# Output-projection start-up: PSUM banks of the eight early row blocks and the late blocks that finish them

A Trainium2 kernel in Tile, reviewed for correctness before it was run.

## The reference

~~~python
import jax
import jax.numpy as jnp
from jax import lax
import numpy as np
D_MODEL = 2048
BATCH = 1
SEQ = 512
DEPTH = 1
D_MIX = D_MODEL
D_RWKV = D_MIX // 2
RWKV_HEAD = 64
RWKV_HEADS = D_RWKV // RWKV_HEAD
D_POOL = D_MIX - D_RWKV
POOL_WINDOWS = (2, 4, 8, 16)
N_POOL_GROUPS = len(POOL_WINDOWS)
POOL_GROUP = D_POOL // N_POOL_GROUPS
DECAY_LORA = max(32, int(round(1.8 * D_RWKV ** 0.5 / 32)) * 32)
AAA_LORA = max(32, int(round(1.8 * D_RWKV ** 0.5 / 32)) * 32)
GATE_LORA = max(32, int(round(0.6 * D_RWKV ** 0.8 / 32)) * 32)
RWKV_SPLITS = (D_RWKV, 2 * D_RWKV, 3 * D_RWKV, 3 * D_RWKV + DECAY_LORA, 3 * D_RWKV + DECAY_LORA + AAA_LORA)
N_RWKV_COLS = 3 * D_RWKV + DECAY_LORA + AAA_LORA + GATE_LORA
D_IN = N_RWKV_COLS + D_POOL
D_FF = ((8 * D_MODEL // 3 + 255) // 256) * 256
CONV_WIDTH = 3
N_MOD = 6
RMS_EPS = 1e-6
GN_EPS = 64e-5
L2_EPS = 1e-12
kernel_name = 'hymba_rwkv7_pool_convffn_adaln'
def _rmsnorm(x, g):
    xf = x.astype(jnp.float32)
    y = xf * lax.rsqrt(jnp.mean(xf * xf, axis=-1, keepdims=True) + RMS_EPS)
    return (y * g.astype(jnp.float32)).astype(x.dtype)
def _token_shift(z):
    return jnp.pad(z, ((0, 0), (1, 0), (0, 0)))[:, :-1]
def _wkv7_scan(r, w, k, v, a, b):
    B, T, H, N = r.shape
    def step(S, inp):
        r_t, w_t, k_t, v_t, a_t, b_t = inp
        sa = jnp.einsum('bhvk,bhk->bhv', S, a_t)
        S = S * w_t[:, :, None, :] + sa[..., None] * b_t[:, :, None, :] + v_t[..., None] * k_t[:, :, None, :]
        y = jnp.einsum('bhvk,bhk->bhv', S, r_t)
        return S, y
    xs = (jnp.moveaxis(r, 1, 0), jnp.moveaxis(w, 1, 0), jnp.moveaxis(k, 1, 0),
          jnp.moveaxis(v, 1, 0), jnp.moveaxis(a, 1, 0), jnp.moveaxis(b, 1, 0))
    S0 = jnp.zeros((B, H, N, N), jnp.float32)
    _, ys = lax.scan(step, S0, xs)
    return jnp.moveaxis(ys, 0, 1)
def _rwkv7_mixer(p, mu, w0, w2, a0, a2, g2, k_k, k_a, r_k, ln_w, ln_b):
    B, T, _ = p.shape
    f32 = jnp.float32
    p = p + mu * (_token_shift(p) - p)
    r, k, v, xw, xa, xg = jnp.split(p, list(RWKV_SPLITS), axis=-1)
    w = -jax.nn.softplus(-(w0 + jnp.tanh(xw) @ w2)) - 0.5
    a = jax.nn.sigmoid(a0 + xa @ a2)
    g = jax.nn.sigmoid(xg) @ g2
    def heads(z):
        return z.reshape(B, T, RWKV_HEADS, RWKV_HEAD)
    kk = heads(k * k_k).astype(f32)
    kk = kk / jnp.maximum(jnp.sqrt(jnp.sum(kk * kk, axis=-1, keepdims=True)), L2_EPS)
    k = k * (1.0 + (a - 1.0) * k_a)
    r_h, k_h, v_h, a_h = heads(r), heads(k), heads(v), heads(a)
    decay = jnp.exp(-jnp.exp(heads(w).astype(f32)))
    y = _wkv7_scan(r_h.astype(f32), decay, k_h.astype(f32), v_h.astype(f32),
                   -kk, kk * a_h.astype(f32))
    mean = jnp.mean(y, axis=-1, keepdims=True)
    var = jnp.mean(jnp.square(y - mean), axis=-1, keepdims=True)
    y = ((y - mean) * lax.rsqrt(var + GN_EPS)).reshape(B, T, D_RWKV)
    y = (y * ln_w.astype(f32) + ln_b.astype(f32)).astype(p.dtype)
    bonus = jnp.sum(r_h * k_h * r_k, axis=-1, keepdims=True) * v_h
    return (y + bonus.reshape(B, T, D_RWKV)) * g
def _pool_mixer(u, pool_w, pool_b, pool_scale):
    B, T, _ = u.shape
    uf = u.astype(jnp.float32).reshape(B, T, N_POOL_GROUPS, POOL_GROUP)
    cs = jnp.cumsum(uf, axis=1)
    pos = jnp.arange(1, T + 1, dtype=jnp.float32)
    outs = []
    for gi, win in enumerate(POOL_WINDOWS):
        c_g = cs[:, :, gi]
        lag = jnp.pad(c_g, ((0, 0), (win, 0), (0, 0)))[:, :T]
        mean = (c_g - lag) / jnp.minimum(pos, win)[None, :, None]
        outs.append(mean - uf[:, :, gi])
    z = jnp.stack(outs, axis=2).astype(u.dtype)
    z = jnp.einsum('btgc,gcd->btgd', z, pool_w) + pool_b
    return z.reshape(B, T, D_POOL) * pool_scale
def _conv_ffn(h, w_up, conv_w, conv_b, w_down):
    T = h.shape[1]
    u = h @ w_up
    up = jnp.pad(u, ((0, 0), (CONV_WIDTH - 1, 0), (0, 0)))
    y = conv_b
    for j in range(CONV_WIDTH):
        y = y + conv_w[j] * up[:, j:j + T]
    val, gate = jnp.split(y, 2, axis=-1)
    return (jax.nn.silu(gate) * val) @ w_down
def setup_inputs(seed: int = 0) -> dict:
    key = jax.random.key(seed)
    ks = jax.random.split(key, 27)
    L = DEPTH
    def nrm(k, shape, scale):
        return jax.random.normal(k, shape, jnp.float32) * scale
    ratio = jnp.arange(D_RWKV, dtype=jnp.float32) / (D_RWKV - 1)
    w0 = (-7.0 + 5.0 * ratio ** 0.85 + 0.5)[None, :] + nrm(ks[5], (L, D_RWKV), 0.1)
    return {
        'x': nrm(ks[0], (BATCH, SEQ, D_MODEL), 1.0),
        'c': nrm(ks[1], (BATCH, D_MODEL), 1.0),
        'w_ada': nrm(ks[2], (L, D_MODEL, N_MOD * D_MODEL), D_MODEL ** -0.5),
        'b_ada': nrm(ks[3], (L, N_MOD * D_MODEL), 0.01),
        'norm1_g': 1.0 + nrm(ks[4], (L, D_MODEL), 0.05),
        'w_in': nrm(ks[6], (L, D_MODEL, D_IN), D_MODEL ** -0.5),
        'mu_shift': jax.random.uniform(ks[7], (L, N_RWKV_COLS), jnp.float32),
        'w0': w0,
        'w2': nrm(ks[8], (L, DECAY_LORA, D_RWKV), 0.5 * DECAY_LORA ** -0.5),
        'a0': nrm(ks[9], (L, D_RWKV), 0.1),
        'a2': nrm(ks[10], (L, AAA_LORA, D_RWKV), AAA_LORA ** -0.5),
        'g2': nrm(ks[11], (L, GATE_LORA, D_RWKV), GATE_LORA ** -0.5),
        'k_k': 0.85 + nrm(ks[12], (L, D_RWKV), 0.05),
        'k_a': 1.0 + nrm(ks[13], (L, D_RWKV), 0.05),
        'r_k': nrm(ks[14], (L, RWKV_HEADS, RWKV_HEAD), 0.1),
        'ln_x_w': 1.0 + nrm(ks[15], (L, D_RWKV), 0.05),
        'ln_x_b': nrm(ks[16], (L, D_RWKV), 0.01),
        'pool_w': nrm(ks[17], (L, N_POOL_GROUPS, POOL_GROUP, POOL_GROUP), POOL_GROUP ** -0.5),
        'pool_b': nrm(ks[18], (L, N_POOL_GROUPS, POOL_GROUP), 0.01),
        'pool_scale': 1.0 + nrm(ks[19], (L, D_POOL), 0.05),
        'w_out': nrm(ks[20], (L, D_MIX, D_MODEL), D_MIX ** -0.5),
        'norm2_g': 1.0 + nrm(ks[21], (L, D_MODEL), 0.05),
        'w_up': nrm(ks[22], (L, D_MODEL, 2 * D_FF), D_MODEL ** -0.5),
        'conv_w': nrm(ks[23], (L, CONV_WIDTH, 2 * D_FF), CONV_WIDTH ** -0.5),
        'conv_b': nrm(ks[24], (L, 2 * D_FF), 0.01),
        'w_down': nrm(ks[25], (L, D_FF, D_MODEL), D_FF ** -0.5),
        'norm_f_g': 1.0 + nrm(ks[26], (D_MODEL,), 0.05),
    }
def reference(x, c, w_ada, b_ada, norm1_g, w_in, mu_shift, w0, w2, a0, a2, g2,
              k_k, k_a, r_k, ln_x_w, ln_x_b, pool_w, pool_b, pool_scale, w_out,
              norm2_g, w_up, conv_w, conv_b, w_down, norm_f_g):
    c_act = jax.nn.silu(c)
    for l in range(DEPTH):
        mod = c_act @ w_ada[l] + b_ada[l]
        sh1, sc1, gt1, sh2, sc2, gt2 = jnp.split(mod[:, None, :], N_MOD, axis=-1)
        h = _rmsnorm(x, norm1_g[l]) * (1.0 + sc1) + sh1
        p = h @ w_in[l]
        y_rwkv = _rwkv7_mixer(p[..., :N_RWKV_COLS], mu_shift[l], w0[l], w2[l], a0[l], a2[l],
                              g2[l], k_k[l], k_a[l], r_k[l], ln_x_w[l], ln_x_b[l])
        y_pool = _pool_mixer(p[..., N_RWKV_COLS:], pool_w[l], pool_b[l], pool_scale[l])
        mix = jnp.concatenate([y_rwkv, y_pool], axis=-1) @ w_out[l]
        x = x + gt1 * mix
        h = _rmsnorm(x, norm2_g[l]) * (1.0 + sc2) + sh2
        x = x + gt2 * _conv_ffn(h, w_up[l], conv_w[l], conv_b[l], w_down[l])
    return _rmsnorm(x, norm_f_g)
_drawn_inputs = setup_inputs
def setup_inputs(seed=0):
    import zlib
    import numpy as np
    out = dict(_drawn_inputs(seed))
    spreads = {}
    factors = {'b_ada': 3.512,
     'w2': 2.745,
     'a0': 5.366,
     'ln_x_w': 4.883,
     'ln_x_b': 46.041,
     'pool_b': 8.0,
     'pool_scale': 2.686,
     'conv_b': 8.0}
    for name, (base, spread) in spreads.items():
        noise = np.random.default_rng([zlib.crc32(name.encode()), seed]).standard_normal(out[name].shape)
        drawn = base * np.exp(spread * noise) if base else spread * noise
        out[name] = jnp.asarray(drawn.astype(out[name].dtype))
    for name, factor in factors.items():
        out[name] = (out[name] * factor).astype(out[name].dtype)
    return out
~~~

## The kernel before

This version deadlocked:

~~~text
DeadlockException: Deadlock detected!
Tile ncw_10314 (needed by I-10315, InstTensorScalarPtr from kernel.py::1474) is waiting for a slot of tag 'ncw' (without tag= or offset=, a tile's tag is its name) of pool 'ea' (bufs=1); all of that tag's slots are held by ngate_7507.
Tile r3_8006 (needed by I-8007, InstDMACopy from kernel.py::1272) is waiting for a slot of tag 'wide' of pool 'rb' (bufs=3); all of that tag's slots are held by r1_7655, r1_7870, r3_7767.
Tile wrow_9124 (needed by I-9126, InstDMACopy from kernel.py::1438) is waiting for a slot of tag 't40' of pool 'ea' (bufs=1); all of that tag's slots are held by ow4_7633.
Tile wquart_10360 (needed by I-10364, InstDMACopy from kernel.py::1597) is waiting for a slot of tag 'x2_0' of pool 'rb' (bufs=1); all of that tag's slots are held by x2_7501.
Tile wquart_10361 (needed by I-10367, InstDMACopy from kernel.py::1600) is waiting for a slot of tag 'x2_2' of pool 'rb' (bufs=1); all of that tag's slots are held by x2_7505.
Tile wquart_10362 (needed by I-10550, InstDMACopy from kernel.py::1597) is waiting for a slot of tag 'x2_1' of pool 'rb' (bufs=1); all of that tag's slots are held by x2_7503.
Tile ow_7841 (needed by I-7842, InstTensorCopy from kernel.py::1214) is waiting for a slot of tag 'w1' of pool 'ea' (bufs=1); all of that tag's slots are held by ow_7693.
Tile wquart_10363 (needed by I-10553, InstDMACopy from kernel.py::1600) is waiting for a slot of tag 'x2_3' of pool 'rb' (bufs=1); all of that tag's slots are held by x2_7735.
[cut]
~~~

Parts that the change does not touch are left out, as marked.

~~~python
from contextlib import ExitStack, nullcontext
import numpy as np
import concourse.bass as bass
import concourse.tile as tile
from concourse import mybir
from concourse._compat import with_exitstack
F32 = mybir.dt.float32
F32R = mybir.dt.float32r
BF16 = mybir.dt.bfloat16
AF = mybir.ActivationFunctionType
ALU = mybir.AluOpType
PSUM = bass.MemoryType.PSUM
P = 128
T = 512
D = 2048
KT = D // P
NF = 44
NP = 8
NC = 4
L = 64
NL = T // L
WC = 512
NWF = 8
NSLOT = 10
LA = 4
NB = 14
NA = 4
WARB = 5
NTILE = 27
PF0 = 5.5
NROW = 5
LEAD = 24
SPAN = 460.0
WARM = 0
VSQ = (2,5)
WHOLE = (0,1,2,3,5,6,8,9,11,12,13)
ADAB = 0.72
Q = float(np.exp(-0.5))
WINS = (2, 4, 8, 16)
COLS = {}
# ... lines 41 to 48 left out
NCOL = _n
WIN_ORDER = ["T0", "T1", "T2", "r0", "k0", "v0", "u6", "u7"]
# ... lines 51 to 53 left out
MIX_ORDER = [14, 15, 10, 11, 12, 13, 0, 1, 2, 3, 4, 5, 6, 7, 8, 9]
@with_exitstack
def block_kernel(ctx, tc, a, out, stop=None, dbg=None):
    nc = tc.nc
    V, S, G, PE = nc.vector, nc.scalar, nc.gpsimd, nc.tensor
    cp = ctx.enter_context(tc.tile_pool(name="const", bufs=1))
    hctx = ExitStack()
    tp = hctx.enter_context(tc.tile_pool(name="tables", bufs=1, side="right"))
    wp = hctx.enter_context(tc.tile_pool(name="wts", bufs=2, side="right"))
    actp = hctx.enter_context(tc.tile_pool(name="act", bufs=1, side="right"))
    p0ctx = ExitStack()
    p0 = p0ctx.enter_context(tc.tile_pool(name="p0", bufs=1))
    crow = p0.tile([P, D], F32, tag="wa", name="crow", bufs=NROW)[0:1, :]
    nc.sync.dma_start(crow, a["c"][0:1, :])
    cmat = cp.tile([P, 2, P], F32, tag="cmat", name="cmat")
    nc.sync.dma_start(cmat, a["cmat"][:, 0:2, :])
    vec = cp.tile([P, NCOL], F32, tag="vec", name="vec")
    nc.sync.dma_start(vec, a["vec"][:, :])
    ident, ones = (cmat[:, i, :] for i in range(2))
    scanm = tp.tile([P, NL, L + 1], F32, tag="scanm", name="scanm")
    nc.gpsimd.memset(scanm, 1.0)
    nc.gpsimd.memset(scanm[:, :, 0:1], 0.0)
    def table(shape, tag, src):
        t = tp.tile(shape, F32, tag=tag, name=tag)
# ... lines 78 to 83 left out
    eps = cp.tile([P, 3], F32, tag="eps", name="eps")
# ... lines 85 to 87 left out
    drv = cp.tile([P, 27 + 8 + 8], F32, tag="drv", name="drv")
# ... lines 89 to 91 left out
    mod = cp.tile([P, 96], F32, tag="mod", name="mod")
    gsc1 = p0.tile([P, KT], F32, tag="gsc1", name="gsc1")
    gsc2 = cp.tile([P, KT], F32, tag="gsc2", name="gsc2")
    bn1 = p0.tile([P, KT], F32, tag="bn1", name="bn1")
    V.scalar_tensor_tensor(bn1, cols("b_ada", 16, 32), 1.0, cols("n1", 0, 16), op0=ALU.add, op1=ALU.mult)
    def load_weights(src, eng=nc.sync):
        raw = wp.tile([P, WC], F32, tag="wraw", name="wraw", bufs=4)
        eng.dma_start(raw, src)
        return raw
    def split_weights(raw, eng=V):
        hi = wp.tile([P, WC], F32R, tag="whi", name="whi", bufs=4)
        S.copy(hi, raw)
        lo = wp.tile([P, WC], F32R, tag="wlo", name="wlo", bufs=4)
        eng.tensor_tensor(lo, raw, hi[:, :].bitcast(F32), op=ALU.subtract)
        return hi, lo
    late = []
    def mm3(ps, wh, wl, xh, xl, start, stop, more=False, hold=False):
        muls = [lambda: PE.matmul(ps, wh, xh, start=start, stop=False, skip_group_check=more),
                lambda: PE.matmul(ps, wh, xl, start=False, stop=False, skip_group_check=more),
# ... lines 111 to 133 left out
    def slots(k):
        pairs[k] = actp.tile([P, 2, T], F32R, tag=f"a{k}", name="ahl")
# ... lines 136 to 149 left out
    def rms_rows(pool, ps, n, dg):
        r = pool.tile([P, NC], F32, tag="rstd", name="rstd", bufs=2)
# ... lines 152 to 165 left out
    LAT = {"P": 0.3, "V": 0.2, "S": 0.2, "Q": 0.0, "G": 0.0}
# ... lines 167 to 205 left out
    def load_x(i):
        xt = p0.tile([P, 2, T], F32, tag=f"x{i}", name=f"x{i}")
# ... lines 208 to 219 left out
    def load_rows(k):
        for n in (2 * k, 2 * k + 1):
            t = yield "Q", 0.35, (lambda n=n: 0.0 if n < NROW else dots.get(n - NROW))
            wa[n] = p0.tile([P, D], F32, tag="wa", name="wa", bufs=NROW)
            nc.sync.dma_start(wa[n], a["ada1"][rows[n], :, :])
            landing("r", n, 1.049, t)
    def loads_whole():
        for n in range(2 * KT):
# ... lines 228 to 230 left out
            if k in WHOLE:
                tag = ("whi", "wlo")[n % 2]
                t = yield "S", 0.42, both(lambda tag=tag: ring(tag), due, lambda n=n: 0.0 if placed[0] == n else None)
                raws[n] = wp.tile([P, WC], F32, tag=tag, name="wall", bufs=4)
# ... lines 235 to 268 left out
    def squares(i):
        sq = p0.tile([P, 2, T], F32, tag="sq", name="sq", bufs=4)
# ... lines 271 to 285 left out
    def warm(t, sq):
        cps = ps00.tile([P, T], F32, tag="c0", name="cps")
# ... lines 288 to 311 left out
    def modulated():
        for k in range(KT):
            h = p0.tile([P, T], F32, tag="h", name="h", bufs=2)
# ... lines 315 to 320 left out
            if k in WHOLE:
                t = yield "S", 0.66, 0.0
                full[k] = p0.tile([P, T], F32, tag="hf", name="hf", bufs=3)
# ... lines 324 to 334 left out
    def weights0():
        for n in range(2 * KT):
# ... lines 337 to 339 left out
            hi = wp.tile([P, WC], F32R, tag="whi", name="whi", bufs=4)
# ... lines 341 to 345 left out
            lo = wp.tile([P, WC], F32R, tag="wlo", name="wlo", bufs=4)
# ... lines 347 to 364 left out
    def spread():
        t = 3.4
        for i in range(4):
            t = yield "P", 1.5, t
            cps = ps00.tile([P, T], F32, tag=f"c{i}", name="cps")
# ... lines 370 to 380 left out
    cb = p0.tile([P, D], F32, tag="cb", name="cb")
    rstd = p0.tile([P, T], F32, tag="rs0", name="rs0")
    with tc.manual_schedule():
        with tc.tile_pool(name="ps00", bufs=1, space=PSUM) as ps00:
            psb = ps00.tile([P, T], F32, tag="bc", name="psb")
# ... lines 386 to 391 left out
        psa = psctx.enter_context(tc.tile_pool(name="psa", bufs=1, space=PSUM))
        pf = [psa.tile([P, T], F32, tag=t, name="pf") for t in ("mm0", "mm1", "pa0", "pa1")]
        for t in ("pb", "py"):
            two = psa.tile([P, 2, T], F32, tag=t, name="pf")
# ... lines 396 to 405 left out
    ra = actx.enter_context(tc.tile_pool(name="ra", bufs=1))
    HS = (slice(0, 64), slice(64, 128))
    items = [(c, e, h, 2 * c + e, 4 * h + c) for c in range(NC) for e in range(2) for h in range(2)]
    diag = [(s, e) for s in range(8) for e in range(2)]
    BS = tuple(slice(32 * b, 32 * b + 32) for b in range(4))
# ... lines 411 to 414 left out
    class Banks:
# ... lines 416 to 422 left out
        def take(self):
            tag = min(self.free, key=self.free.get)
            self.free.pop(tag)
            return psa.tile([P, T], F32, tag=tag, name=tag[:2]), tag
# ... lines 427 to 444 left out
    def rktile(name):
        rk_made[0] += 1
        return ra.tile([P, T], F32, tag="rk", name=name, bufs=3)
    def vtile(name):
        return ra.tile([P, T], F32, tag="v", name=name, bufs=2)
    def rpad(name):
        return ra.tile([P, 16 + T], F32, tag="rpad", name=name, bufs=4)
# ... lines 452 to 455 left out
    sg = ra.tile([P, NL, L + 1], F32, tag="sg", name="sg")
    fdecs = [ra.tile([P, NL, 1], F32, tag=f"fdec{i}", name="fdec") for i in range(2)]
    gd = ra.tile([P, NL, P], F32, tag="gd", name="gd")
    xwa, xg1, xg2 = (ra.tile([P, T], F32, tag=n, name=n) for n in ("xwa", "xg1", "xg2"))
    modq = ra.tile([P, NA, 48], F32, tag="modq", name="modq")
    def load_lw(p):
        qs[p].lw = ra.tile([P, P], F32, tag="lw", name="lw", bufs=2)
        nc.sync.dma_start(qs[p].lw, a["lora"][p, :, 0, :])
    def load_pw(gi):
        t = ra.tile([P, T], F32, tag="post", name="pw") if gi == 3 else rktile("pw")
# ... lines 466 to 503 left out
    def weights():
        land = {0: 0.5, 1: 1.0, 2: 2.0}
        for i in range(4 * NTILE):
# ... lines 507 to 509 left out
            hi = wp.tile([P, WC], F32R, tag="whi", name="whi", bufs=4)
# ... lines 511 to 516 left out
            lo = wp.tile([P, WC], F32R, tag="wlo", name="wlo", bufs=4)
# ... lines 518 to 576 left out
    def pool_front(gi, upad, t):
        win = WINS[gi]
        zs = []
        for i in range(2):
# ... lines 581 to 590 left out
            edge = ra.tile([P, 16], F32, tag="edge", name="edge")
# ... lines 592 to 618 left out
    AT = D // NA
    was, cqs, tada = [], [], {}
    def load_cq(kq):
        t = ra.tile([P, AT], F32, tag="cq", name="cq")
        nc.sync.dma_start(t, cact[0:1, kq * AT : (kq + 1) * AT].partition_broadcast(P))
        cqs.append(t)
    def load_ada(n):
        t = ra.tile([P, AT], F32, tag="war", name="war", bufs=WARB)
# ... lines 627 to 656 left out
    def stage_a(p, q):
# ... lines 658 to 660 left out
        sq = ra.tile([P, T], F32, tag="sq", name="sq")
# ... lines 662 to 672 left out
        al = q.al = ra.tile([P, T], F32, tag="al", name="al")
# ... lines 674 to 682 left out
        cs = ra.tile([P, NL, L + 1], F32, tag="cs", name="cs")
# ... lines 684 to 686 left out
        mid = ra.tile([P, NL, 1], F32, tag="mid", name="mid")
# ... lines 688 to 690 left out
        ep = ra.tile([P, NL, L + 1], F32, tag="ep", name="ep")
        te = yield "S", 0.6, t
        S.activation(ep, cs, AF.Exp, scale=-Q)
        em = q.em = ra.tile([P, NL, L + 1], F32, tag="em", name="em")
# ... lines 695 to 712 left out
        bt = q.bt = ra.tile([P, T], F32, tag="bt", name="bt", bufs=2)
# ... lines 714 to 721 left out
        ar = q.ar = ra.tile([P, 2, NL, L], F32, tag="ar", name="ar", bufs=2)
# ... lines 723 to 728 left out
        sb = q.sb = ra.tile([P, 8, 3, L], F32, tag="sb", name="sb", bufs=2)
        t = yield "P", 1.25, pa.when(max(t, t2), 2)
        pss = [pa.take() for h in range(2)]
        scores([pss[0][0], pss[1][0]], bt, ar)
        for h in range(2):
            tn = yield "V", 0.63, t
            V.tensor_mul(sb[:, 4 * h : 4 * h + 4, 0:2, :], pss[h][0][:, :].rearrange("p (c i t) -> p c i t", c=NC, i=2),
                         masks[:, None, :, :].to_broadcast([P, NC, 2, L]))
            pa.give(pss[h][1], tn)
        nt = sb[:, :, 0, :]
        x4 = q.x4 = ra.tile([P, 8, 2, 32], F32, tag="x4", name="x4", bufs=2)
# ... lines 740 to 745 left out
        nl = ra.tile([64, 16, 16], F32, tag="nl", name="nl")
        t = yield "G", 0.55, tn + 3.5
        G.dma_start(nl, dn[:, :, :])
        xyl = ra.tile([64, 2, 16, 16], F32, tag="xyl", name="xyl")
        t = yield "V", 0.4, t + 4.2
        V.tensor_add(xyl[:, 1, :, :], nl, lanei)
        prod = ra.tile([64, 56], F32, tag="prod", name="prod")
# ... lines 753 to 772 left out
    def stage_k(p, q, t):
# ... lines 774 to 779 left out
        kt = q.kt = ra.tile([P, T], F32, tag="kt", name="kt", bufs=2)
# ... lines 781 to 789 left out
        bv = q.bv = ra.tile([P, T], F32, tag="bv", name="bv", bufs=2)
# ... lines 791 to 799 left out
    def btile(tag="pb"):
        return psa.tile([P, 2, T], F32, tag=tag, name=tag)
    def stage_b(p, q):
# ... lines 803 to 806 left out
        tok = ra.tile([P, 2, 8, L], F32, tag="tok", name="tok")
        rw = ra.tile([P, 8, 2, L], F32, tag="rw", name="rw")
        sk = ra.tile([P, 8, 2, L], F32, tag="sk", name="sk")
# ... lines 810 to 832 left out
        if p:
            yield "-", 0.0, have(qs[p - 1], "done")
            tpy = qs[p - 1].done
        else:
            tpy = 0.0
# ... lines 838 to 844 left out
        q.lg = ra.tile([P, 2, P], F32, tag="lg", name="lg")
        yield "Q", 0.35, 0.0
        nc.sync.dma_start(q.lg, a["lora"][p, :, 1:3, :])
        py = btile("py")
        more = {"start": False, "skip_group_check": True}
        yield "P", 0.6, max(tt, tpy)
        for c, e, h, j, s in items:
            PE.matmul(py[HS[h], e, jl(c)], tok[HS[e], 1, s, :], tok[HS[e], 0, s, :], start=c == 0, stop=False,
                      skip_group_check=True)
        yield "P", 0.6, 0.0
        for c, e, h, j, s in items:
            PE.matmul(py[HS[h], e, jl(NC + c)], tok[HS[e], 0, s, :], sk[HS[e], s, 1, :], stop=False, **more)
        t = yield "-", 0.0, have(q, "inverted")
        x4 = q.x4
        X, Y = x4[:, :, 0, :], x4[:, :, 1, :]
# ... lines 860 to 865 left out
        Tm = ra.tile([P, 8, 32], F32, tag="Tm", name="Tm4")
# ... lines 867 to 891 left out
        Tm = ra.tile([P, 8, 32], F32, tag="Tm", name="Tm")
# ... lines 893 to 926 left out
        for c, e, h, j, s in items:
            PE.matmul(py[HS[h], e, jl(c)], sb[HS[e], s, 2, :], rw[HS[e], s, 1, :], stop=True, **more)
        yield "P", 0.65, 0.0
        for c, e, h, j, s in items:
            PE.matmul(py[HS[h], e, jl(NC + c)], rw[HS[e], s, 1, :], sb[HS[e], s, 1, :], stop=j == 0, **more)
        zg = pg[:, :, :].rearrange("p e (c i t) -> p e c i t", c=NC, i=2)
        for h in range(2):
# ... lines 934 to 936 left out
        hs = rw[:, :, 0, :]
        hi = slice(NC * L, 2 * NC * L)
        t = yield "V", 0.63, t2
        V.tensor_tensor(hs.rearrange("p (c e) d -> p e c d", e=2),
                        py[:, :, 0 : NC * L].rearrange("p e (c d) -> p e c d", c=NC),
                        fdec[:, :, :].rearrange("p (c e) o -> p e c o", e=2).to_broadcast([P, 2, NC, L]), op=ALU.mult)
        zq = ar[:, 1, :, :].rearrange("p (c e) t -> p e c t", e=2)
# ... lines 944 to 953 left out
        for c, e, h, j, s in items:
            if j:
                PE.matmul(py[HS[h], e, jl(NC + c)], hs[HS[h], j - 1, :], ar[HS[h], 1, j, :], stop=True, **more)
        q.left = t
        spawn(2, post(p, q, py, t))
    def ec(t):
        return t[:, :].rearrange("p (c e t) -> p e c t", c=NC, e=2)
    def e4(t):
        return t.rearrange("p e (c t) -> p e c t", c=NC)
    def post(p, q, py, t):
        lg = qs[p].lg
        lo, hi = py[:, :, 0 : NC * L], py[:, :, NC * L : 2 * NC * L]
        rs = ra.tile([P, 2, NC * L], F32, tag="post", name="rs")
        t = yield "S", 0.55, t
        S.activation(rs, hi, AF.Square)
        t = yield "P", 1.1, t
        for e in range(2):
            PE.matmul(py[:, e, 0 : NC * L], bmean, rs[:, e, :], start=True, stop=True)
        t = yield "S", 0.62, t
        S.activation(rs, lo, AF.Ln, bias=eps[:, 1:2])
        tg = yield "P", 1.9, t
        for e in range(2):
            PE.matmul(py[:, e, 0 : NC * L], lg[:, 0, :], ec(xg1)[:, e, :, :], start=True, stop=True)
        for n in range(2):
            PE.matmul(py[:, n, 0 : NC * L], lg[BS[n], 1, :], ec(xg2)[BS[n], n, :, :], start=False, stop=True,
                      tile_position=(32 * n, 0), skip_group_check=True)
        t = yield "S", 0.58, t
# ... lines 981 to 988 left out
        V.tensor_mul(ec(q.bv), e4(rs[:, :, :]), e4(lo))
        q.done = t
        yield "G", 0.54, t
        G.dma_start(mixd[p], q.bv)
# ... lines 993 to 1002 left out
    mlev = ra.tile([P, 32], F32, tag="mlev", name="mlev")
    lanei = ra.tile([64, 16, 16], F32, tag="lanei", name="lanei")
# ... lines 1005 to 1008 left out
    pw3 = load_pw(3)
    mm.free.clear()
    pa.free.clear()
    with tc.manual_schedule():
        for prio, gen in ((0, opening()), (1, all_b()), (2, all_a()), (weights_prio, weights()), (6, projection()), (rows_prio, ada_rows())):
            spawn(prio, gen)
        run()
    for i in range(1, NA):
        V.tensor_add(modq[:, 0, :], modq[:, 0, :], modq[:, i, :])
    V.tensor_add(mod[:, 32:80], modq[:, 0, :], cols("b_ada", 32, 80))
    V.scalar_tensor_tensor(gsc2, mod[:, 64:80], 1.0, cols("n2", 0, 16), op0=ALU.add, op1=ALU.mult)
    M = []
    def load_mix(i):
        t = wp.tile([P, WC], F32, tag="wraw", name="mxl", bufs=4)
        nc.sync.dma_start(t, mixd[MIX_ORDER[i]])
        M.append(split_act(i, t))
    def out_block(f, k0):
        return project(pss[f], a["wout"][f, :, k0 * P : (k0 + 4) * P], M[k0 : k0 + 4], start=k0 == 0, stop=k0 == KT - 4)
    def drive(gen):
        try:
            next(gen)
            while True:
                gen.send(0.0)
        except StopIteration as e:
            return e.value
    zs, _ = drive(pool_front(0, upads[0][1:], 0.0))
    for i in range(4):
        load_mix(i)
    pb, py = btile(), btile("py")
    pss = [pb[:, 0, :], pb[:, 1, :], py[:, 0, :], py[:, 1, :]]
    for f in range(4):
        last = out_block(f, 0)
    with tc.issue_after(last.ins):
        drive(pool_back(0, zs, upads[0][0], 0.0))
    pss += [b.take()[0] for b in (mm, mm, pa, pa)]
    for f in range(4, 8):
        out_block(f, 0)
    psctx.close()
    actx.close()
    if stop == "A":
        return
    rb = ctx.enter_context(tc.tile_pool(name="rb", bufs=1, reuse_waits="tile"))
    psm = ctx.enter_context(tc.tile_pool(name="psm", bufs=8, space=PSUM, reuse_waits="tile"))
    HT = T // 2
    H0, H1 = slice(0, HT), slice(HT, T)
    QW = 4 * P
    def bank():
        return psm.tile([P, T], F32, tag="b", name="b")
    def half(acts, hf):
        sl = slice(hf * HT, (hf + 1) * HT)
        return [t[:, :, sl] for t in acts]
    def mm2(ps, wh, wl, x, start, stop):
        PE.matmul(ps[:, :].rearrange("p (a b) -> p a b", a=2), wh, x, start=start, stop=False)
        PE.matmul(ps[:, 0:HT], wl, x[:, 0, :], start=False, stop=stop)
    def wide(name):
        return rb.tile([P, 4, HT], F32, tag="wide", name=name, bufs=3)
    def quad(i, name, dt=F32):
        return rb.tile([P, 4, T], dt, tag=f"x2_{i}", name=name)
    x2q = []
    x2d = [tc.dram_tile([P, T], F32, name=f"x2d{f}") for f in range(KT)]
    def x2(f, sl=slice(0, T)):
        return x2q[f // 4][:, f % 4, sl]
    acc = rb.tile([P, T], F32, tag="acc", name="acc")
    def lay(pool, sizes):
        for tag, n in sizes:
            pool.tile([P, n], F32, tag=tag, name="lay")
    WS = 4 * QW + 16
# ... lines 1076 to 1079 left out
    ea = ctx.enter_context(tc.tile_pool(name="ea", bufs=1, reuse_waits="tile"))
# ... lines 1081 to 1083 left out
    class Step:
        def __init__(self, raw, mm, after=(), load=None, off=0, hold=False, split=None):
            self.raw, self.mm, self.after, self.load, self.off, self.hold = raw, mm, list(after), load, off, hold
            self.split = split or (lambda: wsplit(self.raw(), self.off))
    def pipeline(steps):
# ... lines 1089 to 1101 left out
        for i, st in enumerate(steps):
            st.mm(*st.w)
            ahead(i + LA, load)
            ahead(i + 2, split)
            todo, carried = carried + ([] if st.hold else st.after), st.after if st.hold else []
            with tc.issue_after(hi_of[0].ins), tc.issue_after(lo_of[0].ins):
                for fn in todo:
                    fn()
    def sumsq(acc, src, lo, hi, fresh, t=None):
        if fresh:
            S.activation(acc[:, lo:hi], src, AF.Square)
        else:
# ... lines 1114 to 1117 left out
            if s_:
                s_.done()
    def residual(f, pss, gate, acc, lo, hi, fresh):
        x = x2(f, slice(lo, hi))
        for ps in pss:
            V.scalar_tensor_tensor(x, ps, gate, x, op0=ALU.mult, op1=ALU.add)
        sumsq(acc, x, lo, hi, fresh)
    def norm_rows(acc):
        pst = bank()
        rms_stats(pst, acc)
        s_ = Slot("rdiag") if free else None
        t = s_.t if s_ else wide("rdiag").rearrange("p a b -> p (a b)")
        return rms_rows(ea, pst, HT // P, t[:, 0:HT]), s_
    def norm_bcast(d):
        dg, s_ = d
        psb = bank()
        rms_bcast(psb, dg, HT // P)
        if s_:
            s_.done()
        return psb[:, 0:HT]
    def normed(q, hs, rstd):
# ... lines 1139 to 1143 left out
    def split4(pool, tag, src):
        t = pool.tile([P, 2, 4, HT], F32R, tag=tag, name=tag)
# ... lines 1146 to 1149 left out
    def first_half():
        for q in (0, 1, 2, 3):
# ... lines 1152 to 1154 left out
            yield
    W1, W2 = slice(0, 2 * QW), slice(2 * QW, 4 * QW)
    QK = (slice(4 * P, 8 * P), slice(8 * P, 12 * P))
    mixa, mixb = quad(3, "mixa"), ea.tile([P, 4, T], F32, tag="t41", name="mixb")
# ... lines 1159 to 1173 left out
    ngate = ea.tile([P, 3 * NF], F32, tag="ncw", name="ngate")
    V.tensor_scalar(ngate[:, 0:KT], mod[:, 32 : 32 + KT], -1.0, None, op0=ALU.mult)
    TO = {}
# ... lines 1177 to 1195 left out
    def osplit(raw, w=None, i=0):
        if w is None:
            hi, lo = (wp.tile([P, WC], F32R, tag=t, name=t, bufs=4) for t in ("whi", "wlo"))
# ... lines 1199 to 1203 left out
    def wtile(i):
        return ea.tile([P, WS], F32R, tag=f"w{i}", name="ow")
# ... lines 1206 to 1216 left out
    def products2(ps, ws, y, start):
        for j, (wh, wl) in enumerate(ws):
            for k in range(4):
                sl = slice(k * P, (k + 1) * P)
                mm3(ps[:, j * HT : (j + 1) * HT], wh[:, sl], wl[:, sl], *y[k], start=start and k == 0, stop=k == 3, more=True)
    def block(ps, wh, wl, k0, hs, start, stop, hold=False):
        for kk in range(4):
            sl = slice(kk * P, (kk + 1) * P)
            mm3(ps, wh[:, sl], wl[:, sl], pairs[k0 + kk][:, 0, hs], pairs[k0 + kk][:, 1, hs], start=start and kk == 0,
                stop=stop and kk == 3, hold=hold and kk == 3)
    def add_x2(f, hs, ps, sign=1):
        g = mod[:, 32 + f : 33 + f] if sign > 0 else ngate[:, f : f + 1]
        V.scalar_tensor_tensor(x2(f, hs), ps, g, x2(f, hs), op0=ALU.mult, op1=ALU.add)
    def add_pair(f, hs, ps, sign=1):
        for j in range(2):
            add_x2(f + j, hs, ps[:, j * HT : (j + 1) * HT], sign)
    def stage_pair(f, hs, ps, sign=1):
        t = wp.tile([P, WC], F32, tag="wraw", name="stage", bufs=4)
        for j in range(2):
            g = mod[:, 32 + f + j : 33 + f + j] if sign > 0 else ngate[:, f + j : f + j + 1]
            S.activation(t[:, j * HT : (j + 1) * HT], ps[:, j * HT : (j + 1) * HT], AF.Copy, scale=g)
        G.dma_start(x2q[f // 4][:, f % 4 : f % 4 + 2, hs], t[:, :].rearrange("p (f t) -> p f t", f=2), accum_op=ALU.add)
    def raw_step(f, k0, mm, after, **kw):
        d = {}
        def load():
            d["w"] = load_weights(a["wout"][f, :, k0 * P : k0 * P + WC])
        return Step(None, mm, after, load, split=kw.pop("split", None) or (lambda: osplit(d["w"])), **kw), d
    def late_blocks():
        out_, prep = [], operands0()
        for f in (4, 5, 6, 7, 0, 1, 2, 3):
            mm = lambda wh, wl, f=f: block(pss[f], wh, wl, 12, slice(0, T), False, True, f == 3)
            out_.append(raw_step(f, 12, mm, [lambda: next(prep, None), lambda f=f: add_x2(f, slice(0, T), pss[f])],
                                 hold=f == 3)[0])
        return out_
    o4 = []
    def out_group():
        out_, firsts = [], []
        def src(f, g):
            return a["wout"][f : f + 2, :, QK[g]].rearrange("f p c -> p f c")
        def two(t):
            return t.rearrange("p (f c) -> p f c", f=2)
        def buf(i):
            while len(o4) <= i // 2:
                o4.append(ea.tile([P, 4 * QW], F32, tag=f"t4{len(o4)}", name="ow4"))
            return o4[i // 2][:, (W1, W2)[i % 2]]
        Y = [[(pairs[k][:, 0, hs], pairs[k][:, 1, hs]) for k in range(4 * g + 4, 4 * g + 8)] for g in range(2) for hs in (H0, H1)]
        def TT(i):
            return [(TO[i][:, 0, k, :], TO[i][:, 1, k, :]) for k in range(4)]
        for h in range(4):
            f, d = 2 * h, {}
            def plain(i, r, g):
                return lambda: nc.sync.dma_start(two(buf(i)), src(r, g))
            def both_(name, r1, g1, r2, g2, d=d):
                def load():
                    d[name] = wide(name).rearrange("p a b -> p (a b)")
                    nc.sync.dma_start(two(d[name]), src(r1, g1))
                    G.dma_start(two(d[name]), src(r2, g2), accum_op=ALU.add)
                return load
            def grown(i, d=d):
                def split():
# ... lines 1277 to 1279 left out
            def mul(key, y, start, d=d):
                def mm(*ws):
                    if start:
                        d[key] = bank()
                    products2(d[key], ws, y(), start)
                return mm
            p1 = Step(None, mul("a", lambda: Y[0], True), [lambda d=d, f=f: stage_pair(f, H0, d["a"])], plain(0, f, 0),
                      split=lambda: split2(buf(0)))
            p3 = Step(None, mul("c", lambda: TT(1), True), [lambda d=d, f=f: add_pair(f + 8, H1, d["c"], -1)],
                      both_("r1", f + 8, 0, f + 8, 1), split=lambda d=d: split2(d["r1"]))
            p2 = Step(None, mul("b", lambda: Y[2], True), [lambda d=d, f=f: stage_pair(f, H0, d["b"])], plain(1, f, 1),
                      split=lambda: split2(buf(1)))
            p4 = Step(None, mul("a", lambda: TT(2), False), [lambda d=d, f=f: add_pair(f, H1, d["a"])], split=grown(0))
            p5 = Step(None, mul("c", lambda: Y[3], False), [lambda d=d, f=f: add_pair(f, H1, d["c"])], split=grown(1))
            p6 = Step(None, mul("a", lambda: TT(3), False), [lambda d=d, f=f: add_pair(f + 8, H1, d["a"], -1)],
                      both_("r3", f, 0, f + 8, 0), split=lambda d=d: split2(d["r3"]))
            p7 = Step(None, mul("a", lambda: TT(4), False), [lambda d=d, f=f: stage_pair(f + 8, H0, d["a"], -1)],
                      plain(2, f + 8, 1), split=lambda: split2(buf(2)))
            if h:
# ... lines 1299 to 1309 left out
    def half_done(f, hs, ps):
        add_x2(f, hs, ps)
        sumsq(acc, x2(f, hs), hs.start, hs.stop, False)
        G.dma_start(x2d[f][:, hs], x2(f, hs))
    first = {}
    def out_halves():
# ... lines 1316 to 1318 left out
        def steps_of(hf, order):
            hs, out_, d = (H0, H1)[hf], [], {}
            for f, e in order:
                def mm(wh, wl, f=f, e=e):
                    if e == 0:
                        d[f] = bank()[:, 0:HT]
                    block(d[f], wh, wl, 12 * e, hs, e == 0, e == 1)
                out_.append(Step(None, mm, [lambda f=f: half_done(f, hs, d[f])] if e else []))
            return out_
        def raw(f, e):
# ... lines 1329 to 1356 left out
        for j in (4, 5, 6, 7, 9, 10, 11, 12):
            hi[j].after.append(lambda: next(steps, None))
        return lo + hi
    pools = {}
    def open_ub():
        hctx.close()
        ub = pools["ub"] = ctx.enter_context(tc.tile_pool(name="ub", bufs=1, side="right", reuse_waits="tile"))
# ... lines 1364 to 1367 left out
    class Slot:
        def __init__(self, name):
            self.home = free.pop(0)
            self.t = self.home[0].tile([P, T], F32, tag=self.home[1], name=name)
        def __getitem__(self, i):
            return self.t[i]
        def done(self):
            free.append(self.home)
    def wsplit(src, off=0):
# ... lines 1377 to 1379 left out
        w = (pools["ub"] if i == 2 else ea).tile([P, WS], F32R, tag=f"w{i}", name="uw")
# ... lines 1381 to 1384 left out
    def product(ps, w, Y, start=True):
        wh, wl = wsplit(w, 16)
        n = w.shape[-1] // P
        for k in range(n):
            sl = slice(k * P, (k + 1) * P)
            y = Y[k // 4]
            mm3(ps, wh[:, sl], wl[:, sl], y[:, 0, k % 4, :], y[:, 1, k % 4, :], start=start and k == 0,
                stop=k == n - 1, more=not start)
    def products(ps, wh, wl, Y, n, start=True):
        for k in range(n):
            sl = slice(k * P, (k + 1) * P)
            y = Y[k // 4]
            mm3(ps, wh[:, sl], wl[:, sl], y[:, 0, k % 4, :], y[:, 1, k % 4, :], start=start and k == 0,
                stop=k == n - 1, more=not start)
    T1, T2, T3, T4, Y22 = ([None, None] for _ in range(5))
# ... lines 1400 to 1429 left out
    def first_steps():
        out_ = []
        rows = []
        for n in range(NB):
            d = {}
            def load(sl, n=n):
                if not rows:
                    rows.extend(ea.tile([P, 4 * QW], F32, tag=f"t4{i}", name="wrow") for i in range(2))
                nc.sync.dma_start(rows[n % 2][:, sl], a["wup"][2 * n, :, sl])
            def mul(d, key, Y):
                def mm(wh, wl):
                    d[key] = bank()[:, 0:HT]
                    products(d[key], wh, wl, Y, KT // 2)
                return mm
            def one(d=d):
                d["u"] = Slot("u1")
                S.copy(d["u"][:, H1], d["a"])
            def two(d=d, n=n):
                V.tensor_add(d["u"][:, H0], d["u"][:, H1], d["b"])
                G.dma_start(early[n], d["u"].t)
                d["u"].done()
            for sl, key, y, fn in ((W1, "a", Y11, one), (W2, "b", Y21, two)):
                out_.append(Step(lambda n=n, sl=sl: rows[n % 2][:, sl], mul(d, key, y), [fn],
# ... lines 1453 to 1455 left out
            if n > 1:
                for st in out_[-2:]:
                    st.after.append(lambda: next(steps, None))
        out_[1].after.append(lambda: norm1.update(dg=norm_rows(acc[:, H1])))
        out_[3].after.append(lambda: norm1.update(rstd=norm_bcast(norm1["dg"])))
# ... lines 1461 to 1472 left out
    ncw = ea.tile([P, 3, NF], F32, tag="ncw", name="ncw")
# ... lines 1474 to 1480 left out
    def finish_pair(j, u1, u2):
        yv, yg = Slot("yv"), Slot("yg")
        conv(u1.t, yv.t, col("cw", j), col("cw", 88 + j), col("cw", 176 + j), col("cb", j))
        u1.done()
        conv(u2.t, yg.t, ncw[:, 0, j : j + 1], ncw[:, 1, j : j + 1], ncw[:, 2, j : j + 1], col("cb", 44 + j))
        u2.done()
        S.activation(yg.t, yg.t, AF.Silu)
        V.tensor_mul(yv.t, yv.t, yg.t)
        yg.done()
        nc.sync.dma_start(ad[j], yv.t)
        yv.done()
    ub = pools["ub"]
    UNITS = [[(ub, f"{t}{g}") for g in range(2)] for t in ("t1", "t2", "y22", "t3")]
    UNITS += [[(ea, "t40"), (ea, "t41")]] + [[(rb, f"y{2 * i + g}") for g in range(2)] for i in range(2)]
    FIRST = [(u, g) for u in (5, 6) for g in range(2)]
    REST = [(u, g) for u in (0, 1, 2, 3, 5) for g in range(2)]
    OPS = dict(zip(("Y11", "Y21", "T1", "T2", "Y22", "T3", "T4"), UNITS))
    ND = 8
    NR = NF - 3 * ND
    def act_pair(i, u, g):
        pool, tag = UNITS[u][g]
        t = pool.tile([P, 2, 2, T], F32R, tag=tag, name="act2")
        for n in range(2):
# ... lines 1504 to 1506 left out
            V.tensor_tensor(t[:, 1, n, :], s_.t, t[:, 0, n, :].bitcast(F32), op=ALU.subtract)
            s_.done()
        return [t[:, :, n, :] for n in range(2)]
    def rest_load(i, eng):
        u, g = REST[i]
        pool, tag = UNITS[u][g]
        t = pool.tile([P, 2, 2, T], F32R, tag=tag, name="act2")
# ... lines 1514 to 1522 left out
    def make(name, g, src, n=4, i0=0):
        if i0 == 0:
            pool, tag = OPS[name][g]
            ops[name][g] = pool.tile([P, 2, 4, HT], F32R, tag=tag, name=name)
        t = ops[name][g]
        sl = slice(i0, i0 + n)
        S.copy(t[:, 0, sl, :], src)
        V.tensor_tensor(t[:, 1, sl, :], src, t[:, 0, sl, :].bitcast(F32), op=ALU.subtract)
# ... lines 1531 to 1569 left out
    def last_operand(name, g):
        for h in held:
            if h[:2] != (name, g):
                continue
            make(name, g, pairwise(h[2]), 2, h[3])
            h[2].done()
    A1, A3 = [], []
    prep = operands()
    def ahead_of_down(j):
        if j == NF - 1:
# ... lines 1580 to 1582 left out
    def last_product(p):
        j, u1, u2, b, w22, x = p
        product(b, w22, T4, start=False)
        if x is None:
            S.copy(u2[:, H0], b)
        else:
            V.tensor_add(u2[:, H0], x[:, H0], b)
            x.done()
        finish_pair(j, u1, u2)
    order = [j for n in range(NB) for j in (NB + n, n)] + list(range(2 * NB, NF))
    wq = [rb.tile([P, 4 * QW], F32, tag=f"x2_{i}", name="wquart") for i in (0, 2, 1, 3)]
    for n, j in enumerate(order):
# ... lines 1595 to 1603 left out
        G.dma_start(r3, a["wup"][2 * j + 1, :, W1], accum_op=ALU.add)
        pa = bank()[:, 0:HT]
        cap = Slot("cap")
        if j < NB:
            u1 = Slot("u1")
            nc.sync.dma_start(u1.t, early[j])
        else:
# ... lines 1611 to 1614 left out
            u1 = Slot("u1")
            pb = bank()[:, 0:HT]
            product(pb, w12, Y21)
            V.tensor_add(u1[:, H0], cap[:, H0], pb)
        ahead_of_down(j)
        u2 = Slot("u2")
        pc = bank()[:, 0:HT]
        product(pc, r1, T1)
        S.copy(cap[:, H1], pc)
# ... lines 1624 to 1635 left out
        V.tensor_add(r4, r2, w12)
        product(pc, r4, Y22, start=False)
        V.tensor_add(u1[:, H1], cap[:, H0], pc)
        ahead_of_down(j)
        if j < NB:
            pd = bank()[:, 0:HT]
            product(pd, r3, T3)
            V.tensor_add(u2[:, H1], cap[:, H0], cap[:, H1])
            V.tensor_add(u2[:, H1], u2[:, H1], pd)
            pend = (j, u1, u2, pd, w22, cap)
        else:
            product(pa, r3, T3, start=False)
            V.tensor_add(u2[:, H1], cap[:, H1], pa)
            cap.done()
            pend = (j, u1, u2, pa, w22, None)
    yd = [tc.dram_tile([P, T], F32, name=f"yd{f}") for f in range(KT)]
    def queue(*args, **kw):
        with tc.issue_after(g_of[0].ins) if g_of[0] else nullcontext():
            g_of[0] = G.dma_start(*args, **kw)
    def tiles(ps, wh, wl, acts, first, last, hold):
        n = len(acts)
        for k, x in enumerate(acts):
            sl = slice(k * P, (k + 1) * P)
            mm3(ps, wh[:, sl], wl[:, sl], x[:, 0, :], x[:, 1, :], start=first and k == 0, stop=last and k == n - 1,
                hold=hold and k == n - 1)
    def stored(f, ps):
        s_ = Slot("yd")
        S.copy(s_.t, ps)
        queue(yd[f], s_.t)
        s_.done()
    def row_step(get, f, k0, n, acts, ps, first=True, last=True, **kw):
        d = {}
        def load():
            d["w"] = get()[:, 0 : n * P]
            nc.sync.dma_start(d["w"], a["wdn"][f, :, k0 * P : (k0 + n) * P])
        def mm(wh, wl):
            if first:
                ps.append(bank())
            x = acts()
            tiles(ps[0][:, 0 : x[0].shape[-1]], wh, wl, x, first, last, kw.get("hold", False))
        return Step(lambda: d["w"], mm, load=load, **kw)
    def spread(k):
        for _ in range(k):
            next(prep, None)
    def wide_row():
        return wide("wd").rearrange("p a b -> p (a b)")
    def plain_steps():
        out_ = []
        for f in range(KT):
            ps = []
            after = [lambda f=f, ps=ps: stored(f, ps[0]), lambda f=f: spread(2 if f > 1 else 1)]
            if f in (KT // 2 + 2, KT // 2 + 4):
                after.append(lambda i=(f - KT // 2) // 2 - 1: pair_load(i))
            out_.append(row_step(wide_row, f, 0, ND, lambda: A1, ps, after=after, hold=f == KT - 1))
        out_[-1].after += [lambda: last_operand("T3", 0), lambda: last_operand("T3", 1)]
        j, u1, u2, b, w22, x = pend
# ... lines 1692 to 1697 left out
    def pair_load(f):
        for i in range(2):
            n = 2 * (f % 2) + i
            if f < 2:
                wq4[n] = rb.tile([P, 4 * QW], F32, tag=f"x2_{(0, 2, 1, 3)[n]}", name="wd4")
            nc.sync.dma_start(wq4[n], a["wdn"][f + i * NWF, :, ND * P : 3 * ND * P])
    def group_steps():
        out_, before = [], None
        for f in range(NWF):
# ... lines 1707 to 1714 left out
            def mul(d, key, op, start=True):
                def mm(wh, wl):
                    if start:
                        d[key] = bank()[:, 0:HT]
# ... lines 1719 to 1763 left out
    def down_row():
# ... lines 1765 to 1768 left out
        if not wd2:
            wd2.append(ea.tile([P, 2, 2 * QW], F32, tag="t41", name="wd2"))
        return wd2[0][:, i - 3, :]
    BLOCKS = [(k0, min(8, NR - k0)) for k0 in range(0, NR, 8)]
# ... lines 1773 to 1781 left out
    def gate_load(i):
        if i < KT:
            wa2[i] = rb.tile([P, D], F32, tag=f"y{2 + i % 2}", name="wa2")
# ... lines 1785 to 1820 left out
    def gate_begin():
        cb.append(ea.tile([P, D], F32, tag="t40", name="cb2"))
# ... lines 1823 to 1884 left out
def pack(x, c, w_ada, b_ada, norm1_g, w_in, mu_shift, w0, w2, a0, a2, g2, k_k, k_a, r_k, ln_x_w, ln_x_b,
         pool_w, pool_b, pool_scale, w_out, norm2_g, w_up, conv_w, conv_b, w_down, norm_f_g):
    f = np.float32
    A = lambda t: np.asarray(t, f)
    C = np.ascontiguousarray
# ... lines 1890 to 1899 left out
    mu[3328:] = np.tile(mu[3328:3360], 4)
# ... lines 1901 to 1918 left out
    for i, n in enumerate(WIN_ORDER):
        w = 32 if n == "T2" else P
        blk[i] = np.tile(wi[:, starts[n] : starts[n] + w].reshape(KT, P, w), (1, 1, P // w))
# ... lines 1922 to 1934 left out
    lora[:, :, 2, :] = np.tile(A(g2[0])[128:].reshape(32, NP, P).transpose(1, 0, 2), (1, 4, 1))
# ... lines 1936 to 1948 left out
def kernel(**inputs):
# ... lines 1950 to 1953 left out
    args = {
        n: nc.dram_tensor(n, v.shape, mybir.dt.from_np(v.dtype), kind="ExternalInput").ap()
        for n, v in arrays.items()
    }
    out = nc.dram_tensor("out", (P, KT, T), F32, kind="ExternalOutput").ap()
# ... lines 1959 to 1964 left out
~~~

## The change

The output projection starts row blocks in PSUM while the mixer phase ends, and finishes them once the last mix rows are ready. The eighth block (f = 3) no longer occupies half of the old pool's `py` tile across the pool change. It runs wholly in the late phase on a bank of the new `psm` pool, as two steps over k 0..3 and k 12..15. When the first grouped product asks for a bank, no old-pool accumulator is then waiting on the delayed final update, so the scheduler can proceed.

~~~diff
--- before.py
+++ after.py
@@ -1034,10 +1034,10 @@
     zs, _ = drive(pool_front(0, upads[0][1:], 0.0))
     for i in range(4):
         load_mix(i)
     pb, py = btile(), btile("py")
-    pss = [pb[:, 0, :], pb[:, 1, :], py[:, 0, :], py[:, 1, :]]
-    for f in range(4):
+    pss = [pb[:, 0, :], pb[:, 1, :], py[:, 0, :], None]
+    for f in range(3):
         last = out_block(f, 0)
     with tc.issue_after(last.ins):
         drive(pool_back(0, zs, upads[0][0], 0.0))
     pss += [b.take()[0] for b in (mm, mm, pa, pa)]
@@ -1242,12 +1242,15 @@
             d["w"] = load_weights(a["wout"][f, :, k0 * P : k0 * P + WC])
         return Step(None, mm, after, load, split=kw.pop("split", None) or (lambda: osplit(d["w"])), **kw), d
     def late_blocks():
         out_, prep = [], operands0()
-        for f in (4, 5, 6, 7, 0, 1, 2, 3):
-            mm = lambda wh, wl, f=f: block(pss[f], wh, wl, 12, slice(0, T), False, True, f == 3)
-            out_.append(raw_step(f, 12, mm, [lambda: next(prep, None), lambda f=f: add_x2(f, slice(0, T), pss[f])],
-                                 hold=f == 3)[0])
+        for f, k0 in [(f, 12) for f in (4, 5, 6, 7, 0, 1, 2)] + [(3, 0), (3, 12)]:
+            def mm(wh, wl, f=f, k0=k0):
+                if k0 == 0:
+                    pss[f] = bank()
+                block(pss[f], wh, wl, k0, slice(0, T), k0 == 0, k0 > 0, (f, k0) == (3, 12))
+            done = [lambda f=f: add_x2(f, slice(0, T), pss[f])] if k0 else []
+            out_.append(raw_step(f, k0, mm, [lambda: next(prep, None)] + done, hold=(f, k0) == (3, 12))[0])
         return out_
     o4 = []
     def out_group():
         out_, firsts = [], []
~~~

## The check

The check is the build for the chip, then a run in the instruction-level simulator with its race detector on. The run must end, and the outputs must be finite and agree with the reference within bounds. The ways it can end:

A. it passes
B. a data race: two accesses to the same memory (SBUF, PSUM or DRAM) that nothing orders, a PSUM bank conflict among them
C. a semaphore race: a wait that different increments can meet, or an increment or clear that is not ordered with a wait and can change what the wait sees
D. deadlock or hang: instructions wait on each other for ever, whether the build finds the cycle, the simulator stops, or the run times out
E. NaN or inf turns up in an output or on the way
F. wrong values: finite, but they differ from the reference by more than the check allows
G. a read of memory that was never written or still holds another tile's data, or an access out of bounds
H. the build refuses the kernel: no space, an operand or instruction that the hardware rules do not allow, or a check of the builder such as low-precision accumulation
I. the chip stops the program with an error

## The review, before the run

**Why the old form could stall.** Block f = 3 was last and had `hold`, so its `add_x2(3)` was carried into the todo list of the next step, p1 of `out_group`. That list is emitted under `tc.issue_after(hi_of[0].ins), tc.issue_after(lo_of[0].ins)`, behind the split two steps ahead.

The ids in the report fit this order: `ow4_7633` is p1's load, `r1_7655` p3's, `ow_7693` p3's split and `ow_7841` p6's split. With `hold`, f = 3's last three matmuls are kept back too, and are issued behind p1's first matmul. If p1's bank overlaps `py`, p1 needs `py` released, which needs those held matmuls, which wait behind p1's first. That would close a cycle. The visible report shows no `psm` line, so this is an inference.

**New bank order.** The first `bank()` is now taken by step (3, 0). The old tiles under `psm` are f = 4..7 and `pb`, plus `py` with only f = 2 live. Their `add_x2` calls sit in the todo lists of steps 0..6, none held. Step 6's list follows the split of step 8, an `osplit` into `whi`/`wlo` (bufs=4), which needs step 4 finished and nothing from step 7. So (3, 0) can get its bank even if it lies over `py`.

p1 then takes a second slot of eight. `add_x2(3)` is still carried past p1, but the bank it holds is a separate `psm` tile. Each h needs three banks (a, b, c), so with pss[3] there are four. No cycle is visible whichever end slots are taken from.

**Accumulation.** `block(..., k0 == 0, k0 > 0, ...)` gives start only on (3, 0), kk = 0, and stop only on (3, 12), kk = 3. No other group writes that bank between them. A [P, 512] fp32 tile is one 2 KiB bank, and the Trainium skill's PSUM page confines a first matmul's clearing to the bank it writes, so other blocks keep their partial sums. The unused `py[:, 1, :]` is neither written nor read in the shown code.

**Operands.** (3, 0) reads `pairs[0..3]` late. `out_halves` later calls `block(d[f], wh, wl, 12 * e, ...)`, which also needs `pairs[0..3]`, so they must stay alive. The weights `a["wout"][f, :, 0 : WC]` are the slice `out_block(3, 0)` used. Coverage of f = 3 is k 0..3, 12..15, and 4..11 from the grouped products: nothing missing or doubled.

**Closures.** `mm` binds f and k0 as defaults. `pss[f]` in `done` is read after the bank is assigned. `done` is empty for (3, 0), so the gated add occurs once.

**Operand generator.** Nine steps now call `next(prep, None)` instead of eight. Emission previously got through with eight, and the default absorbs exhaustion. The eighth chunk, probably including the load of the fourth x2 quad, moves one step earlier. It still follows the earlier chunks, and Tile tracks its dependencies.

**Buffers.** One more raw load and split pass through `wraw`, `whi` and `wlo` with four buffers each. Load distance 4 and split distance 2 fit. The `stage` tiles in `wraw` still come after the late loads are requested.

**Early phase.** `last` is now f = 2's final matmul. `pool_back` follows it before mm and pa are taken, as before.

**Numerics.** The same three split products are accumulated in the same k order into fp32.

**Least trust.** The hand-over from `psa` to `psm` under `reuse_waits="tile"`, together with `hold` and `issue_after`. The report is cut and several helpers are hidden, so another wait in `out_group` or later could remain. That is the main alternative.

Chances: A 0.63, B 0.03, C 0.01, D 0.21, E 0.01, F 0.05, G 0.03, H 0.03, I 0.00.

Forecast: A.

## The result

The version gave wrong values.

~~~text
output 0 (1, 512, 2048): relative error 4.021e-01 (under 2e-2 is asked for); farthest at (0, 354, 69): -6.216390132904053 for 1.8832701444625854
~~~

## The repair

A later version passed the same check. Against the failing version:

~~~diff
--- before.py
+++ after.py
@@ -1212,19 +1212,19 @@
         w = wtile(i)
         hi, lo = w[:, 16 : 16 + 2 * WC], w[:, 2 * QW + 16 : 2 * QW + 16 + 2 * WC]
         hi_of[0] = S.copy(hi, src)
         lo_of[0] = V.tensor_tensor(lo, src, hi.bitcast(F32), op=ALU.subtract)
         return [(hi[:, j * WC : j * WC + WC], lo[:, j * WC : j * WC + WC]) for j in range(2)]
     def products2(ps, ws, y, start):
         for j, (wh, wl) in enumerate(ws):
             for k in range(4):
                 sl = slice(k * P, (k + 1) * P)
-                mm3(ps[:, j * HT : (j + 1) * HT], wh[:, sl], wl[:, sl], *y[k], start=start and k == 0, stop=k == 3, more=True)
+                mm3(ps[:, j * HT : (j + 1) * HT], wh[:, sl], wl[:, sl], *y[k], start=start and j == 0 and k == 0, stop=k == 3, more=True)
     def block(ps, wh, wl, k0, hs, start, stop, hold=False):
         for kk in range(4):
             sl = slice(kk * P, (kk + 1) * P)
             mm3(ps, wh[:, sl], wl[:, sl], pairs[k0 + kk][:, 0, hs], pairs[k0 + kk][:, 1, hs], start=start and kk == 0,
                 stop=stop and kk == 3, hold=hold and kk == 3)
     def add_x2(f, hs, ps, sign=1):
         g = mod[:, 32 + f : 33 + f] if sign > 0 else ngate[:, f : f + 1]
         V.scalar_tensor_tensor(x2(f, hs), ps, g, x2(f, hs), op0=ALU.mult, op1=ALU.add)
     def add_pair(f, hs, ps, sign=1):
~~~

## Why

**The lines.** The cause is `products2`, which the change did not touch:

`mm3(ps[:, j * HT : (j + 1) * HT], ..., start=start and k == 0, stop=k == 3, more=True)`

`ps` is a tile from `bank()`, [P, 512] fp32, which is one 2 KiB bank. `HT` is 256, so j = 0 and j = 1 write the left and right halves of that bank. With `start=True` the bank gets two starting matmuls, one for each j at k = 0.

**What the second start does.** By the Trainium skill's PSUM page, a first matmul clears the written-bits of the whole bank on the quadrants it writes, not only of its own columns. The data stay. The order for a starting product is:

1. j = 0, k = 0..3: the bits are cleared, the left half is overwritten, then summed. Its bits are set.
2. j = 1, k = 0: all bits of the bank are cleared again, those of the finished left half included.
3. j = 1, k = 0..3: the right half is summed. Only its bits are set.

Read now, both halves are right. So the reads that directly follow p1, p2 and p3 are right. Key `"b"` has only p2, and is unharmed.

**Where values are lost.** p4, p6 and p7 call `mul("a", ..., False)` on the bank that p1 started, and p5 calls `mul("c", ..., False)` on p3's bank. The first of these on each bank, p4 on `"a"` if they run in the order defined and p5 on `"c"`, meets clear bits in the left half. Its first matmul there overwrites instead of adding. From then on the left half of `"a"` lacks p1's product, and the left half of `"c"` after p5 lacks p3's. The right halves are complete.

**Which rows.** `add_pair` and `stage_pair` read j = 0 as row f, j = 1 as row f + 1, with `f = 2 * h`. Rows 0, 2, 4 and 6 go wrong in H1 (p4, p5). Rows 8, 10, 12 and 14 go wrong in H1 (p6) and in H0 (p7). The values stay finite, and the second norm and the feed-forward part carry the error into every feature of a token. Hence a relative error of 4.021e-01 with no NaN. The farthest point, token 354 and feature 69, lies in H1. If features are numbered row * 128 + partition, it is in row 0, a row hit directly. That agrees with the account but does not prove it.

**Why only now.** `products2` is the same in the version that deadlocked. That version stopped before any output could be compared. The change let the program finish, and its moved block f = 3 has a single start in its own bank.

**The repair.** Its one changed expression is `start=start and j == 0 and k == 0`. The j = 0 start clears the bits of the whole bank, and nothing clears them again. The first matmul of j = 1 finds clear bits and overwrites, which is what a start would have done for it. A later `start=False` product then finds bits set in both halves and adds. This cures the fault; no check is loosened. `more=True`, which sets `skip_group_check`, was there before and stays. Nothing else differs, and the later version passed, so that expression alone decides.

**Not settled.** The printed result does not split the error over rows. The order of p4 to p7 for later h is in lines left out, though `d["a"]` and `d["c"]` must exist before they are added to.

## On a chip

Yes: the Trainium skill's PSUM page reports, as measured on trn2, that a second starting matmul in one bank and quadrant clears the first group's bits, so that group's next accumulating matmul overwrites its partial sum, and no error is raised. A chip would thus give the same kind of silently wrong rows; this version was not run on one.

## The review in hindsight

The review stated the rule that decides the case, then used it only between banks: "confines a first matmul's clearing to the bank it writes, so other blocks keep their partial sums". It did not ask which bank holds two groups. `products2` was printed in full: `ps[:, j * HT : (j + 1) * HT]` gives two groups in one bank, and `start=start and k == 0` starts both. `mul("a", lambda: TT(2), False)` then adds to that bank.

The line "4..11 from the grouped products: nothing missing or doubled" was about f = 3 and holds for it, since row 3 is a j = 1 half. But it counted k tiles and took the sums of the grouped products as sound without following their flags, so the even rows were missed. "Numerics" likewise spoke only of the moved block. The earlier version had ended in a deadlock, so no comparison of that version's outputs had vouched for `products2`; it deserved the same trace as the changed lines.

`stage_b` shows the same pattern as the repair: `start=c == 0` starts each bank and partition half of `py` once, and the later groups pass `start=False`.

The review was right that the deadlock goes away: the run ended with outputs. Its checks of the moved block also stand, since the repair leaves that block alone.

## What to carry to other kernels

When two accumulation groups are open at once in a PSUM bank and quadrant, count the starting matmuls per bank and quadrant, not per group: a second start clears the first group's bits. A group that does not start needs clear bits, or zeros, in its own columns when it begins, so check that the groups' columns are disjoint and, where one start serves them all, that it is issued first. Reading right after the first product hides the mistake, because a start clears bits and not data; look for a later product that adds to the same bank. After a deadlock is fixed, trace unchanged code that never ran to a comparison as if it were new, above all where a group check is skipped.
